# A change to a kernel

A Trainium2 kernel in raw Bass. Each change is traced through the code before it is run; then its result is given, and at the end why.

## The inputs

From the reference program:

~~~python
D_MODEL = 1024
BATCH = 1
SEQ = 512
DEPTH = 1
M_HEADS = 4
M_V_DIM = 128
M_QK_DIM = 64
M_CHUNK = 64
A_HEADS = 8
A_HEAD_DIM = 64
WINDOWS = (128, 512, 2048)
DILATIONS = (1, 4, 16)
ROT_DIM = A_HEAD_DIM // 4
ROPE_THETA = 500000.0
MIX_WIDTH = M_HEADS * M_V_DIM + A_HEADS * A_HEAD_DIM
IN_SPLITS = (M_HEADS * M_QK_DIM, M_HEADS * M_QK_DIM, M_HEADS * M_V_DIM, M_HEADS * M_V_DIM,
             4 * M_HEADS, A_HEADS * A_HEAD_DIM, A_HEADS * A_HEAD_DIM, A_HEADS * A_HEAD_DIM)
IN_COLS = sum(IN_SPLITS)
D_FF = 2816
N_MOD = 9
HALF_STEP = 0.5
EPS = 1e-6
NEG_INF = -1e30
DEPTH_2 = 2
RMS_EPS = 1e-6
LN_EPS = 1e-5
MIX_WIDTH_2 = D_MODEL
POOL_WIDTH = MIX_WIDTH_2 // 2
POOL_WINDOWS = (2, 4, 8, 16)
POOL_GROUPS = len(POOL_WINDOWS)
POOL_GROUP_DIM = POOL_WIDTH // POOL_GROUPS
SSM_WIDTH = MIX_WIDTH_2 - POOL_WIDTH
SSM_GROUP_DIM = 16
SSM_GROUPS = SSM_WIDTH // SSM_GROUP_DIM
SSM_STATE = 64
DT_MIN = 0.001
DT_MAX = 0.1
CONV_CHANNELS = D_MODEL
CONV_KERNEL = 31
def setup_inputs(seed=0):
    out = dict(first_inputs(seed))
    for name, value in second_inputs(seed + 1).items():
        if name != "x":
            out[name + "_2"] = value
    return out
def setup_inputs(seed=0):
    import zlib
    import numpy as np
    out = dict(_drawn_inputs(seed))
    spreads = {}
    factors = {'g_ffn1': 8.0,
     'g_mix': 7.428,
     'g_q': 8.0,
     'g_k': 8.0,
     'g_mh': 64.0,
     'g_ffn2': 8.0,
     'pool_scale_2': 3.244,
     'ssm_log_dt_2': 19.77,
     'ssm_a_re_2': 64.0,
     'ssm_a_im_2': 19.319,
     'ssm_b_re_2': 30.32,
     'ssm_b_im_2': 29.632,
     'ssm_c_re_2': 30.032,
     'ssm_c_im_2': 30.176,
     'conv_b_2': 4.371,
     'conv_ln_g_2': 2.742,
     'conv_ln_b_2': 8.0}
    for name, (base, spread) in spreads.items():
        noise = np.random.default_rng([zlib.crc32(name.encode()), seed]).standard_normal(out[name].shape)
        drawn = base * np.exp(spread * noise) if base else spread * noise
        out[name] = __import__('jax').numpy.asarray(drawn.astype(out[name].dtype))
    for name, factor in factors.items():
        out[name] = (out[name] * factor).astype(out[name].dtype)
    return out
~~~

## The kernel

This version passes the check below. Parts that the changes do not touch are left out, as marked.

~~~python
from contextlib import ExitStack
import numpy as np
import concourse.bass as bass
from concourse import mybir
F32 = mybir.dt.float32
F32R = mybir.dt.float32r
ALU = mybir.AluOpType
ACT = mybir.ActivationFunctionType
P = 128
S = 512
D = 1024
KT = D // P
ST = S // P
FF = 2816
HALF = FF // P // 2
# ... lines 16 to 23 left out
T_ODD = T_EOUT + KT
T_OOUT = T_ODD + 3 * KT
T_END = T_OOUT + KT
# ... lines 27 to 34 left out
MAGIC = 1.5 * 2 ** 23
TURN = [6.28125, 0.0019350051879882812, 3.019916050561733e-07]
EVEN_IN = 16
EVEN_TILES = [4, 5, 6, 7, 8, 0, 9, 1, 10, 2, 11, 3, 12, 13, 14, 15]
MAT = 8
# ... lines 40 to 46 stand in the diff
            + [("aq", t, 1552 + t * P) for t in range(4)] + [("ak", t, 2064 + t * P) for t in range(4)]
            + [("av", t, 2576 + t * P) for t in range(4)])
FIRST, LATER = 13, 12
MSTEPS = 8 * MH
PER_STEP = LATER * KT // MSTEPS
# ... lines 52 to 65 left out
def constants():
# ... lines 67 to 76 left out
    cos, sin = np.ones((DH, S), f), np.zeros((DH, S), f)
# ... lines 78 to 80 left out
    for base in (0, DH):
        for r in range(half):
            swap[base + half + r, base + r] = swap[base + r, base + half + r] = 1
    heads = np.kron(np.eye(2, dtype=f), np.ones((DH, DH), f))
# ... lines 85 to 91 left out
    return {"pool_edge": np.ascontiguousarray(np.broadcast_to(edge, (P, 4, 16))), "ident": np.eye(P, dtype=f), "ln_count": ln_count, "causal": causal,
            "rope_cos": np.tile(cos, (2, 1)), "rope_sin": np.tile(sin, (2, 1)),
            "swap": swap, "head_ones": heads, "strip": strip, "pick": pick}
def upto(eng, sem, value):
    if isinstance(value, int) and value <= 0:
        return
    eng.wait_ge(sem, value)
def rounds(eng, first, last, body, peel=False):
    if peel:
        body(first)
        first += 1
    if first < last:
        with eng.Fori(first, last) as i:
# ... lines 105 to 109 left out
def build_program(nc, a, out):
    ctx = ExitStack()
    with ctx:
        place = [(nc.sbuf_base + 31) // 32 * 32]
        at_of = {}
        def sb(name, shape, dt=F32):
# ... lines 116 to 118 left out
            at_of[name] = off
            return nc.alloc_sbuf_tensor_at(name, shape, dt, offset=off)
        def sem(name):
            return ctx.enter_context(nc.semaphore(name))
# ... lines 123 to 125 left out
        a_hi = sb("a_hi", [P, HALF * S], F32R)
        a_lo = sb("a_lo", [P, HALF * S], F32R)
# ... lines 128 to 130 left out
        ident = sb("ident", [P, P])
        ones = sb("ones", [P, P])
# ... lines 133 to 139 left out
        rs = sb("rs", [P, S])
        sq = sb("sq", [P, 2, S])
# ... lines 142 to 146 left out
        def region(start, size):
            at = [start]
            def put(name, shape, dt=F32):
                off = at[0]
                at[0] += (4 * int(np.prod(shape[1:])) + 31) // 32 * 32
                assert at[0] <= start + size, (name, at[0] - start - size)
                return nc.alloc_sbuf_tensor_at(name, shape, dt, offset=off)
            return put
        H_AT = at_of["h_hi"]
        put = region(arena, nc.sbuf_usable_end - arena)
# ... lines 157 to 166 left out
        put = region(at_of["a_hi"] + KT * S * 4, 3 * S * 4)
# ... lines 168 to 170 left out
        put = region(at_of["a_lo"] + KT * S * 4, 3 * S * 4)
# ... lines 172 to 186 left out
        put = region(at_of["a_hi"] + MH * S * 4, MH * S * 4)
        dg = put("dg", [P, 2, ST, P])
        p_m = put("p_m", [P, 2, S])
        put = region(at_of["a_lo"] + MH * S * 4, MH * S * 4)
        e_m = put("e_m", [P, 2, S])
        put = region(at_of["a_hi"], MH * S * 4)
        num_f = put("num_f", [P, MH, S])
        put = region(at_of["a_lo"], MH * S * 4)
# ... lines 195 to 197 left out
        den_r = rs[0:GR]
        put = region(H_AT, 2 * KT * S * 4)
# ... lines 200 to 203 left out
        put = region(arena, nc.sbuf_usable_end - arena)
# ... lines 205 to 222 left out
        wt_of = [wt_s[:, 0], wt_s[:, 1], sq[:, 0], sq[:, 1]]
        put = region(arena, nc.sbuf_usable_end - arena)
# ... lines 225 to 231 left out
        put = region(at_of["a_hi"] + 4 * S * 4, 3 * S * 4)
        pads = put("pads", [P, 2, 16 + S])
        put = region(at_of["a_hi"] + 7 * S * 4, 4 * S * 4)
        zs = put("zs", [P, 4, S])
        put = region(at_of["a_lo"] + 4 * S * 4, 7 * S * 4)
        uc = put("uc", [P, 4, 8, NC])
        pv = put("pv", [P, 2, 16 + S])
        zp = [sq[:, 0], sq[:, 1], tmp2[:, 0], tmp2[:, 1]]
        mag_c = mx[:, 0, 0:GP]
        mag_l = mx[:, 1, 0:GP]
        put = region(arena, nc.sbuf_usable_end - arena)
        cv = put("cv", [P, KT, S])
        zo = put("zo", [P, KT, S])
        gb = put("gb", [P, 2, TAPS - 1 + S])
        pacc = put("pacc", [P, 2, S])
        cw = put("cw", [P, KT, TAPS])
        tap_of = [tmp2[:, 0], tmp2[:, 1], sq[:, 0], sq[:, 1]]
        cw_rows = put("cw_rows", [TAPS, D])
# ... lines 250 to 255 stand in the diff
        ada_w = sb("ada_w", [P, KT, D])
        ada_acc = sb("ada_acc", [P, D])
        ada_acc1 = sb("ada_acc1", [P, D])
        rows = sb("rows", [P, P])
        rows2 = sb("rows2", [P, P])
        ps = [ctx.enter_context(nc.psum_tensor(f"ps{i}", [P, S], F32)) for i in range(8)]
# ... lines 262 to 302 left out
                                                         sem("yt_ready"), sem("yp_done"))
        y_ready, pw_self, win_ready = sem("y_ready"), sem("pw_self"), sem("win_ready")
        pd_ready, pool_mixed, pp_ready = sem("pd_ready"), sem("pool_mixed"), sem("pp_ready")
        yh_ready, yl_ready, glu_t, glu_read, gp_ready = (sem("yh_ready"), sem("yl_ready"), sem("glu_t"),
# ... lines 307 to 313 stand in the diff
        cn_ready, cs_ready, yo_ready, fin_ready = sem("cn_ready"), sem("cs_ready"), sem("yo_ready"), sem("fin_ready")
        out_t, out_copied, out_stored = sem("out_t"), [sem("out_copied0"), sem("out_copied1")], sem("out_stored")
        block = ctx.enter_context(nc.Block())
        def sublayer(sub):
# ... lines 318 to 327 left out
        def _(sp):
# ... lines 329 to 338 left out
            sp.dma_start(ident[:], a["ident"]).then_inc(const_in, 16)
# ... lines 340 to 382 left out
            for n in range(3 * KT):
                load(0, T_ODD + n, cols_of(a["odd_w_in_2"][0], [D, 0, 2 * D][n % 3] + n // 3 * P))
            for n in range(KT):
                load(0, T_OOUT + n, rows_of(a["odd_w_out_2"][0], n))
# ... lines 387 to 392 left out
        def _(pool):
            pool.memset(rows[:], 0.0).then_inc(zeroed, 1)
            pool.memset(ones[:], 1.0).then_inc(zeroed, 1)
            pool.memset(eps[:], EPS).then_inc(zeroed, 1)
            def ada_load(q, j, kt):
                upto(pool, ada_done, q * KT + (kt - KT + 1))
                pool.dma_start(ada_w[:, kt], a["w_ada"][0][kt * P:(kt + 1) * P, bass.ds(j * D, D)]) \
# ... lines 400 to 416 left out
            def set_up():
# ... lines 418 to 437 left out
                def link(ins):
                    count[0] += 1
                    ins.then_inc(pool_self, 1)
                    pool.wait_ge(pool_self, count[0])
# ... lines 442 to 498 left out
                for k in range(LEVELS):
                    if k == 0:
                        c_, s_ = bas[:, 9], bas[:, 8]
                    else:
# ... lines 503 to 505 left out
                        pool.tensor_tensor(w_r, t0, t1, ALU.subtract)
# ... lines 507 to 519 left out
                for k in range(LEVELS - STEP):
# ... lines 521 to 528 left out
                    pool.tensor_tensor(tab[:, 0, :, n:2 * n], of_c[0], of_c[1], ALU.subtract)
# ... lines 530 to 578 left out
                    windows(g)
            def odd_mixer():
                pool.wait_ge(mix_ready, 2 * KT)
                pool.dma_start(cw_rows[:], a["conv_w_2"][0]).then_inc(cw_in, 16)
                pool.memset(ln_eps[:], 1e-5)
# ... lines 584 to 590 stand in the diff
            set_up()
            even_mixer()
            odd_mixer()
        @block.scalar
        def _(act):
            act.wait_ge(cols_ready, 1)
            act.activation(cs[:], cols[:, C_C:C_C + KT], ACT.Silu).then_inc(silu_c, 1)
            def hi(i, c):
                act.wait_ge(w_loaded[c % RING], i * 16 + (c // RING + 1) * 16)
                upto(act, w_used, i * RING + (c - RING + 1))
                act.activation(w_hi[:, c % RING], w_in[:, c % RING], ACT.Copy).then_inc(w_hi_ready, 1)
            def square(n, kt):
                upto(act, sq_used, n * KT + kt - 1)
                act.activation(sq[:, kt % 2], xT[:, kt], ACT.Square).then_inc(sq_ready, 1)
            def norm_rs(n):
                act.preload_act_table_set("natural_log_exp_and_others")
                act.wait_ge(sq_used, (n + 1) * KT)
                act.activation(rs[:], ps[0][:], ACT.Ln, bias=eps[:], scale=1.0 / D).then_inc(ln_ready, 1)
                act.wait_ge(ln_ready, n + 1)
                act.activation(rs[:], rs[:], ACT.Exp, scale=-0.5).then_inc(rs_ready, 1)
            def modulate(m, shift):
                for kt in range(KT):
                    act.wait_ge(hn_ready, m * KT + kt + 1)
                    if shift is None:
                        act.activation(h_hi[:, kt], hn[kt % 4], ACT.Copy).then_inc(h_hi_ready, 1)
                    else:
                        act.activation(h_hi[:, kt], hn[kt % 4], ACT.Identity, bias=shift[:, kt:kt + 1]) \
                            .then_inc(h_hi_ready, 1)
            def ffn(n, norm_after, aside=None):
                for half in range(2):
                    t0, F0 = T_FFN[n] + half * 3 * HALF, (2 * n + half) * HALF
                    def hidden(i, f):
                        for j in range(2):
                            hi(i, t0 + 2 * f + 2 + j)
# ... lines 625 to 627 left out
                        act.activation(a_hi[:, bass.ds(i * (2 * S) + f * S, S)], tmp2[:, f % 2], ACT.Copy) \
# ... lines 629 to 636 left out
                    rounds(act, 0, 2, lambda i: [hi(i, t1 + 2 + j) for j in range(4)])
                    hi(0, t1 + 10)
                    hi(0, t1 + 11)
# ... lines 640 to 646 left out
                    hi(0, t1 + 12)
            for kt in range(KT + 1):
                if kt < KT:
                    act.wait_ge(x_t, kt + 1)
                    act.activation(xT[:, kt], ps[kt][:], ACT.Copy).then_inc(x_ready, 1)
# ... lines 652 to 655 left out
            for c in range(2):
                hi(0, c)
# ... lines 658 to 661 left out
            def take(n, qk, v):
                what, t, _ = IN_TILES[n]
                bank = ps[n % 4 if n < FIRST else n % 2]
                hi(0, T_MIX + n + 2)
                act.wait_ge(w_used, T_MIX + n + 1)
                if what == "mq":
                    act.activation(mq[:, t], bank[:], ACT.Copy).then_inc(proj_read, 1)
                elif what == "mk":
                    act.activation(mk[:, t], bank[:], ACT.Copy, scale=0.125).then_inc(proj_read, 1)
                elif what in ("aq", "ak"):
                    upto(act, qk_n, qk - 1)
                    act.activation(tmp[:, qk % 2], bank[:], ACT.Copy)
                    act.activation(tmp2[:, qk % 2], bank[:], ACT.Square).then_inc(proj_read, 1)
                elif what in ("mv", "av"):
                    upto(act, v_t, v - 1)
                    act.activation(sq[:, v % 2], bank[:], ACT.Copy).then_inc(proj_read, 1)
                elif what == "mo":
                    act.activation(mo[:, t], bank[:], ACT.Tanh, scale=0.5).then_inc(proj_read, 1)
            def project_posts():
                for n in range(FIRST):
                    take(n, 0, n - 5)
                    if n == 2:
# ... lines 684 to 686 left out
                        act.activation(e_g, e_g, ACT.Ln, bias=ones[0:GR, 0:1]).then_inc(lsig, 1)
                    if n == 4:
                        act.wait_ge(g_chain, 11)
                        act.activation(exp_m[:], fm_g, ACT.Exp, scale=-1.0).then_inc(em_ready, 1)
            def mlstm():
# ... lines 692 to 703 left out
                def keep_num(u):
                    act.wait_ge(p_used, 4 * u + 4)
                    act.activation(num_of[u], ps[6][:], ACT.Copy).then_inc(num_ready, 1)
                decay(0)
                for j in range(MSTEPS):
# ... lines 709 to 714 left out
                    for m in ends_at(j - 1):
                        if m < 8:
# ... lines 717 to 720 left out
                            act.activation(rs2[:, m % 2], rs2[:, m % 2], ACT.Exp, scale=-0.5).then_inc(qk_rs, 1)
                keep_num(2 * MH - 1)
            def head_part(s):
                h, part = divmod(s - TAIL - 2, 4)
                if part == 0 and 0 <= h < MH:
                    act.wait_ge(hm_ready, h + 1)
                    upto(act, hsum, h - 1)
                    act.activation(sq[:, h % 2], num_of[2 * h], ACT.Square).then_inc(hsq_ready, 1)
                if part == 1 and 0 <= h < MH:
                    act.wait_ge(hsum, h + 1)
                    act.activation(rs_of[h], ps[5][:], ACT.Ln, bias=eps[:], scale=1.0 / P).then_inc(hrs, 1)
                    act.wait_ge(hrs, 2 * h + 1)
                    act.activation(rs_of[h], rs_of[h], ACT.Exp, scale=-0.5).then_inc(hrs, 1)
                if part == 3 and 0 <= h < MH:
                    act.wait_ge(hy_ready, h + 1)
                    act.activation(a_hi[:, h * S:(h + 1) * S], tmp2[:, h % 2], ACT.Copy).then_inc(mix_hi, 1)
# ... lines 737 to 749 left out
            def pair_hi(i):
                act.wait_ge(pv_ready, 2 * i + 2)
                act.activation(a_hi[:, (MH + i) * S:(MH + i + 1) * S], ps[6 + i % 2][:], ACT.Copy).then_inc(mix_hi, 1)
            def copy_pt(eng, s):
# ... lines 754 to 756 left out
                eng.activation(pt_a[:, head % 2, :, (s % 4) * P:(s % 4 + 1) * P],
                               ps[3][:].rearrange("p (t q) -> p t q", q=P), ACT.Copy).then_inc(pt_ready[0], 1)
            def project_out(t0, x_before, norm_after):
                for n in range(KT):
                    if t0 + n + 2 < T_END:
                        hi(0, t0 + n + 2)
# ... lines 763 to 785 left out
            def even_mixer():
                for n in range(EVEN_IN):
                    hi(0, T_EVEN + n + 2)
                    t = (n - 7) // 2
                    if n == 7 + 2 * t and 0 <= t < 4:
                        act.wait_ge(yc_done, t + 1)
                        for m in range(2):
                            ins = act.activation(
                                uy[0:NC].rearrange("p (l g r h) -> p r g l h", l=L, g=4, r=2)[:, m],
                                ps[3 + m][0:NC, :].rearrange("p (g l h) -> p g l h", g=4, l=L), ACT.Copy)
# ... lines 796 to 798 left out
                    if n < 4:
# ... lines 800 to 802 left out
                        act.activation(us[:, n], bank, ACT.Copy).then_inc(even_read, 1)
                    elif n < 12 and n % 2 == 0:
                        act.activation(zp[(n - 4) // 2], bank, ACT.Silu).then_inc(even_read, 1)
                    elif n < 12:
# ... lines 807 to 809 left out
                        act.activation(pv[:, g % 2, 16:], bank, ACT.Copy).then_inc(even_read, 1)
# ... lines 811 to 813 left out
                    if 0 <= t < 4:
                        act.wait_ge(uc_done, t + 1)
                        act.activation(uc[:, t].rearrange("p g c -> p (g c)"), ps[5][:], ACT.Copy).then_inc(uc_ready, 1)
                    t = n - 1
                    if 0 <= t < 4:
                        act.wait_ge(ut_done, t + 1)
                        for m in range(2):
                            ins = act.activation(
                                uy[0:NC].rearrange("p (g d h) -> p d g h", g=8, d=L)[:, 4 * m:4 * m + 4],
                                ps[3 + m][0:NC, :].rearrange("p (d g h) -> p d g h", d=4, g=8), ACT.Copy)
# ... lines 824 to 829 left out
                for q in range(4):
                    hi(0, T_GLU + q + 2)
                    act.wait_ge(w_used, T_GLU + q // 2 * 2 + 2)
                    upto(act, glu_read, q - 1)
                    act.activation(tmp[:, q % 2], ps[[6, 7, 2, 3][q]][:], ACT.Tanh, scale=0.5).then_inc(glu_t, 1)
                    act.wait_ge(gp_ready, q + 1)
                    act.activation(a_hi[:, (4 + q) * S:(5 + q) * S], tmp2[:, q % 2], ACT.Copy).then_inc(mix_hi, 1)
            def pool_hi(g):
                act.wait_ge(pp_ready, g + 1)
                act.activation(a_hi[:, g * S:(g + 1) * S], zp[g], ACT.Copy).then_inc(mix_hi, 1)
            def y_hi(t):
                act.wait_ge(w_used, T_GLU)
                act.wait_ge(y_ready, t + 1)
                act.activation(h_hi[:, t], us[:, t], ACT.Copy).then_inc(yh_ready, 1)
            def odd_mixer():
                for n in range(3 * KT):
                    hi(0, T_ODD + n + 2)
# ... lines 847 to 849 left out
                        act.wait_ge(h_ready, 5 * KT)
                    if n % 3 == 0:
                        upto(act, g_ready, t - 1)
                        act.activation(tmp[:, t % 2], ps[n % 4][:], ACT.Tanh, scale=0.5).then_inc(odd_read, 1)
# ... lines 854 to 876 stand in the diff
                        act.wait_ge(cn_ready, t + 1)
                        upto(act, yo_ready, t - 1)
                        act.activation(tmp[:, t % 2], cv[:, t], ACT.Silu, scale=cols[:, LN_G + t:LN_G + t + 1],
                                       bias=cols[:, LN_B + t:LN_B + t + 1]).then_inc(cs_ready, 1)
# ... lines 881 to 888 stand in the diff
            def first_tap(t):
                act.wait_ge(g_ready, t + 1)
                upto(act, cv_ready, t - 1)
                act.activation(pacc[:, t % 2], gb[:, t % 2, 0:S], ACT.Identity, scale=cw[:, t, 0:1],
                               bias=cols[:, CONV_B + t:CONV_B + t + 1]).then_inc(tap_ready, 1)
# ... lines 894 to 911 left out
            for st in range(ST):
                act.wait_ge(out_t, KT)
                act.activation(o_rows[:, st, 0:S], ps[2 * st][:], ACT.Copy).then_inc(out_copied[0], 1)
        @block.vector
        def _(dve):
            chain = [0]
            def link(ins):
                chain[0] += 1
                ins.then_inc(dve_self, 1)
                dve.wait_ge(dve_self, chain[0])
# ... lines 922 to 925 left out
            def lo(i, c):
                dve.wait_ge(w_hi_ready, i * RING + (c + 1))
                dve.tensor_tensor(w_lo[:, c % RING], w_in[:, c % RING], w_hi[:, c % RING].bitcast(F32),
                                  ALU.subtract).then_inc(w_split, 1)
            def ada_add(q, kt):
                acc = ada_sum_of(q)
                dve.wait_ge(ada_in[kt], q * 16 + 16)
                if kt == 0:
                    if not (isinstance(q, int) and q < 2):
                        dve.wait_ge(ada_sum, q)
                    dve.tensor_scalar(acc, ada_w[:, 0], cs[:, 0:1], None, ALU.mult).then_inc(ada_done, 1)
                else:
                    dve.wait_ge(ada_done, q * KT + kt)
                    dve.scalar_tensor_tensor(acc, ada_w[:, kt], cs[:, kt:kt + 1], acc,
# ... lines 940 to 948 left out
            def modulate(n, m, scale, shift):
                dve.wait_ge(rs_ready, n + 1)
                for kt in range(KT + 2):
                    if kt < KT:
                        if kt >= 4:
                            dve.wait_ge(h_ready, m * KT + kt - 3)
                        dve.scalar_tensor_tensor(hn[kt % 4], xT[:, kt], scale[:, kt:kt + 1], rs[:],
                                                 ALU.mult, ALU.mult).then_inc(hn_ready, 1)
                    if kt >= 2:
                        j = kt - 2
                        dve.wait_ge(h_hi_ready, m * KT + j + 1)
                        dve.scalar_tensor_tensor(h_lo[:, j], hn[j % 4], 0.0 if shift is None else shift[:, j:j + 1],
                                                 h_hi[:, j].bitcast(F32), ALU.add, ALU.subtract).then_inc(h_ready, 1)
            def ffn(n, sub, ada, aside=None):
                for half in range(2):
                    t0, F0 = T_FFN[n] + half * 3 * HALF, (2 * n + half) * HALF
                    def hidden(i, f, q=None):
                        for j in range(2):
                            lo(i, t0 + 2 * f + 2 + j)
# ... lines 968 to 976 left out
                        dve.tensor_tensor(a_lo[:, at], tmp2[:, f % 2], a_hi[:, at].bitcast(F32), ALU.subtract) \
# ... lines 978 to 1080 left out
            def gates_2():
                dve.wait_ge(lsig, 2)
                dve.scalar_tensor_tensor(lf_g, z_g, 0.0, e_g, ALU.min, ALU.subtract).then_inc(g_chain, 1)
# ... lines 1084 to 1092 left out
                dve.tensor_tensor(gval[:], li_g, f_g, ALU.subtract).then_inc(g_chain, 1)
# ... lines 1094 to 1147 left out
            def head_part(s):
# ... lines 1149 to 1158 left out
                if part == 2 and 1 <= h <= MH:
                    g = h - 1
                    dve.wait_ge(mix_hi, HI_HEAD[g])
                    dve.tensor_tensor(a_lo[:, g * S:(g + 1) * S], tmp2[:, g % 2],
                                      a_hi[:, g * S:(g + 1) * S].bitcast(F32), ALU.subtract).then_inc(mix_ready, 1)
# ... lines 1164 to 1222 left out
            def set_up(half, at):
# ... lines 1224 to 1246 left out
                if (half, at) == (0, 4):
# ... lines 1248 to 1260 left out
                    link(dve.tensor_tensor(b(16), b(16), b(18), ALU.subtract))
# ... lines 1262 to 1273 left out
            def even_mixer():
                p1, p2 = (tmp[:, j].rearrange("p (r x) -> p r x", r=2) for j in range(2))
                def states(t):
# ... lines 1277 to 1285 left out
                    link(dve.tensor_tensor(p1[:, 1], p1[:, 1], p2[:, 0], ALU.subtract))
# ... lines 1287 to 1296 left out
                    dve.tensor_tensor(x_re, z1[0], z2[1], ALU.subtract)
# ... lines 1298 to 1305 left out
                def y_lo(t):
                    dve.wait_ge(yh_ready, t + 1)
                    dve.tensor_tensor(h_lo[:, t], us[:, t], h_hi[:, t].bitcast(F32), ALU.subtract).then_inc(yl_ready, 1)
                for n in range(GP + 2):
                    if n < EVEN_IN:
                        lo(0, T_EVEN + n + 2)
# ... lines 1312 to 1317 left out
                    if n in (7, 9, 11, 13):
                        g = (n - 7) // 2
                        dve.wait_ge(win_ready, g + 1)
                        dve.scalar_tensor_tensor(pv[:, g % 2, 16:], pads[:, g % 2, 16:], 0.5 ** (g + 1),
                                                 pv[:, g % 2, 16:], ALU.mult, ALU.subtract).then_inc(pd_ready, 1)
# ... lines 1323 to 1327 left out
                    if n in (11, 13, 15, 17):
# ... lines 1329 to 1331 left out
                        dve.tensor_tensor(a_lo[:, at], zp[g], a_hi[:, at].bitcast(F32), ALU.subtract) \
# ... lines 1333 to 1335 left out
                for q in range(4):
                    lo(0, T_GLU + q + 2)
# ... lines 1338 to 1347 left out
                    dve.tensor_tensor(a_lo[:, at], tmp2[:, q % 2], a_hi[:, at].bitcast(F32), ALU.subtract) \
                        .then_inc(mix_ready, 1)
            def odd_mixer():
                dve.wait_ge(cw_t, 1)
                dve.wait_ge(mix_ready, 2 * KT)
                dve.tensor_scalar(cw[:], ps[5][:, 0:KT * 32].rearrange("p (t k) -> p t k", k=32)[:, :, 0:TAPS],
# ... lines 1354 to 1404 stand in the diff
                        dve.tensor_tensor(zo[:, t - 1], tmp[:, (t - 1) % 2], zo[:, t - 1], ALU.mult).then_inc(yo_ready, 1)
                    if t >= 2:
                        dve.wait_ge(mix_hi, 2 * KT + t - 1)
                        at = slice((t - 2) * S, (t - 1) * S)
                        dve.tensor_tensor(a_lo[:, at], zo[:, t - 2], a_hi[:, at].bitcast(F32), ALU.subtract) \
                            .then_inc(mix_ready, 1)
                    if t >= 3 and T_OOUT + t + 1 < T_END:
                        lo(0, T_OOUT + t + 1)
# ... lines 1413 to 1415 left out
            for kt in range(KT):
                dve.wait_ge(x_new, X_FIN)
                dve.scalar_tensor_tensor(xT[:, kt], xT[:, kt], cols[:, G_FINAL + kt:G_FINAL + kt + 1], rs[:],
# ... lines 1419 to 1431 left out
            for kt in range(KT):
                dve.scalar_tensor_tensor(xT[:, kt], xT[:, kt], cols[:, G_LAST + kt:G_LAST + kt + 1], rs[:],
# ... lines 1434 to 1438 left out
        def _(pe):
            pe.wait_ge(const_in, 16 * (len(ROWS) + 4 + 1 + 2))
            pe.wait_ge(zeroed, 3)
            pe.transpose(ps[0][:, 0:N_COLS], rows[0:N_COLS, :], ident[0:N_COLS, 0:N_COLS]).then_inc(cols_t, 1)
            pe.transpose(ps[1][:, 0:72], rows2[0:72, :], ident[0:72, 0:72]).then_inc(cols_t, 1)
            pe.wait_ge(x_in, 16)
            pe.wait_ge(cols_ready, 2)
            for kt in range(KT):
                for st in range(ST):
                    mm = pe.transpose(ps[kt][:, st * P:(st + 1) * P], x_rows[:, st, kt * P:(kt + 1) * P], ident[:])
                mm.then_inc(x_t, 1)
            def norm_sum(n, kt):
                pe.wait_ge(sq_ready, n * KT + kt + 1)
                pe.matmul(ps[0][:], ones[:], sq[:, kt % 2], start=(kt == 0), stop=(kt == KT - 1)) \
                    .then_inc(sq_used, 1)
            def ada_reduce(q):
                pe.wait_ge(ada_done, q * KT + KT)
                upto(pe, mod_ready, q)
                for nt in range(KT):
                    mm = pe.matmul(ps[7][:, nt:nt + 1], ada_sum_of(q)[:, nt * P:(nt + 1) * P], ones[:, 0:1],
# ... lines 1459 to 1570 left out
            def spread(bank, row, src):
                return pe.matmul(bank, ident[0:GR, row:row + 1].to_broadcast([GR, P]), src, start=True, stop=True)
            def mlstm():
                steps = [(u, st, a0, a1) for u in range(2 * MH) for st, a0, a1 in SPANS[u % 2]]
                def scores(j):
                    u, st, a0, a1 = steps[j]
                    h, off = u // 2, u // 2 % 2 * DH
                    if j % 4 == 0:
# ... lines 1579 to 1583 left out
                        spread(ps[3][:], u % 2 * 32 + h, neg_m[:]).then_inc(bm_ready, 1)
# ... lines 1585 to 1632 left out
            def attention():
# ... lines 1634 to 1655 left out
                def head_part(s):
                    h, part = divmod(s - TAIL, 4)
                    if part == 0 and 0 <= h < MH:
                        pe.wait_ge(den_ready, 1)
                        upto(pe, hrs, 2 * h - 1)
                        spread(ps[5][:], h, den_r).then_inc(br_ready, 1)
                    if part == 1 and 0 <= h < MH:
                        pe.wait_ge(br_used, h + 1)
                        spread(ps[5][:], 32 + h, den_r).then_inc(br_ready, 1)
                    if part == 3 and 0 <= h < MH:
                        pe.wait_ge(hsq_ready, h + 1)
                        pe.matmul(ps[5][:], ones[:], sq[:, h % 2], start=True, stop=True).then_inc(hsum, 1)
# ... lines 1668 to 1697 left out
            def set_up(half, at):
# ... lines 1699 to 1707 left out
                if half == 1 and at < 4:
# ... lines 1709 to 1714 left out
                    for ri in range(2):
                        for q in range(4):
                            mm = pe.transpose(ps[b0 + ri][:, q * P:(q + 1) * P], xm[:, t % 2, ri * 4 + q], ident[:])
# ... lines 1718 to 1725 left out
            def even_mixer():
                def rows_by_chunk(t):
                    pe.wait_ge(even_read, t + 1)
                    for d in range(L):
                        mm = pe.transpose(ps[3 + d // 4][0:NC, d % 4 * P:(d % 4 + 1) * P],
                                          us[:, t].rearrange("p (c l) -> p l c", l=L)[:, L - 1 - d], ident[:])
                    mm.then_inc(ut_done, 1)
                def chunk_columns(t):
                    pe.wait_ge(ut_ready, t + 1)
                    upto(pe, uc_ready, t)
                    for g in range(8):
                        mm = pe.transpose(ps[5][:, g * NC:(g + 1) * NC], uy[0:NC, g * P:(g + 1) * P], ident[0:NC, 0:NC])
# ... lines 1738 to 1767 left out
                def columns_back(t):
                    pe.wait_ge(yt_ready, t + 1)
                    upto(pe, y_ready, t)
                    for l in range(L):
                        mm = pe.transpose(ps[5][:, l * NC:(l + 1) * NC],
                                          uy[0:NC, l * P:(l + 1) * P], ident[0:NC, 0:NC])
# ... lines 1774 to 1797 left out
                for q in range(4):
                    c = T_GLU + q
                    pe.wait_ge(w_split, c + 1)
                    for m in range(2):
                        for k in range(4):
                            if q == 0:
                                pe.wait_ge(yl_ready, k + 1)
                            bank = ps[[4, 6, 0, 2][q] + m][:]
                            pe.matmul(bank, w_hi[:, c % RING, 2 * k + m], h_hi[:, k], start=(k == 0), stop=False)
                            pe.matmul(bank, w_hi[:, c % RING, 2 * k + m], h_lo[:, k], start=False, stop=False)
# ... lines 1808 to 1815 stand in the diff
                    mm = pe.transpose(ps[5][:, t * 32:t * 32 + TAPS], cw_rows[:, t * P:(t + 1) * P],
                                      ident[0:TAPS, 0:TAPS])
                mm.then_inc(cw_t, 1)
                for n in range(3 * KT):
                    if n == 0:
                        pe.wait_ge(rs_ready, N_ODD + 1)
                        project_pair(T_ODD, 4 * KT)
                    upto(pe, odd_read, n - 3 - (n - 1) // 3)
# ... lines 1824 to 1836 stand in the diff
                    pe.wait_ge(mix_ready, mixed + j + 1)
                    for n in range(KT):
                        mm = three(ps[n][:], (t0 + j) % RING, n, a_hi[:, j * S:(j + 1) * S],
                                   a_lo[:, j * S:(j + 1) * S], j == 0, False)
# ... lines 1841 to 1843 left out
                for n in range(KT):
                    for j in range(KT - 3, KT):
                        mm = three(ps[n][:], (t0 + j) % RING, n, a_hi[:, j * S:(j + 1) * S],
                                   a_lo[:, j * S:(j + 1) * S], False, j == KT - 1)
# ... lines 1848 to 1868 left out
            project_out_by_rows(T_OOUT, 2 * KT, N_LAST)
            for kt in range(KT):
                pe.wait_ge(fin_ready, kt + 1)
                for st in range(ST):
                    mm = pe.transpose(ps[2 * st + kt // 4][:, kt % 4 * P:(kt % 4 + 1) * P],
                                      xT[:, kt, st * P:(st + 1) * P], ident[:])
# ... lines 1875 to 1880 left out
def kernel(**inputs):
# ... lines 1882 to 1889 left out
    out = nc.dram_tensor("out", (1, S, D), F32, kind="ExternalOutput").ap()
# ... lines 1891 to 1893 left out
~~~

## The check

Each version is built for the chip and then run in the instruction-level simulator with its race detector on. The run must end, and the outputs must be finite and agree with the reference within bounds. A version can fail by a data race, a semaphore race, a deadlock, NaN or inf, wrong values, a read of memory that it has not written, or a refusal by the build. The simulator fills memory that was never written with NaN and refuses most reads of bytes that still belong to an earlier tile. The race detector takes semaphore waits and drains, with what follows from them, as order. Queue order serves between TensorE's matmuls and transposes, except in the row-tile case below; on another engine it does not order a compute instruction's write after an earlier compute instruction's read, whatever the distance. It also counts as data races, when nothing orders them, two engines on one PSUM bank and 32-partition quadrant, reads included; two matmuls from different row tiles of one tiling mode into one bank and quadrant; and two Pool instructions in which different Q7 cores both read or both write the same 16 partitions, the cores being counted from each operand's start partition. A wait on an engine's compute instruction covers its earlier compute instructions. Most reads of SBUF or PSUM bytes last written under another tensor's name are refused, padding included.

## Change 1, to the kernel above

~~~diff
--- before.py
+++ after.py
@@ -40,7 +40,12 @@
 SEC = 3
 GLU_TILES = [0, 2, 1, 3]
 TAPS = 31
-POOL_TAPS = 13
+PE_TAPS = [0] * 6 + [8, 9]
+POOL_TAPS = [13] * 6 + [11, 8]
+DVE_TAPS = [TAPS - 1 - p - q for p, q in zip(POOL_TAPS, PE_TAPS)]
+PE_OF = [(t, 1 + POOL_TAPS[t] + j) for t in range(8) for j in range(PE_TAPS[t])]
+def of_tiles(taps, t):
+    return sum(taps[:t])
 MH, AH, DH = 4, 8, 64
 IN_TILES = ([("gates", 0, 1536)] + [("mq", t, t * P) for t in range(2)] + [("mk", t, 256 + t * P) for t in range(2)]
             + [("mv", t, 512 + t * P) for t in range(4)] + [("mo", t, 1024 + t * P) for t in range(4)]
@@ -250,6 +255,11 @@
         ln_eps = put("ln_eps", [P, 1])
         put = region(arena, nc.sbuf_usable_end - arena)
         o_rows = put("o_rows", [P, ST, D])
+        put = region(at_of["a_lo"] + 2 * S * 4, 6 * S * 4)
+        dgc = put("dgc", [P, sum(PE_TAPS), P])
+        put = region(at_of["a_hi"] + KT * S * 4, 3 * S * 4)
+        lsq = put("lsq", [P, 2, S])
+        m0n = put("m0n", [P, S])
         mats_d = nc.dram_tensor("mats_d", [4, P, SEC, MAT * P], F32).ap()
         put = region(at_of["a_hi"], HALF * S * 4)
         x_rows = put("x_rows", [P, ST, D])
@@ -307,7 +317,7 @@
                                                          sem("glu_read"), sem("gp_ready"))
         cw_in, cw_t, cw_ready, odd_zero = sem("cw_in"), sem("cw_t"), sem("cw_ready"), sem("odd_zero")
         tap_ready, g_ready, odd_read, pool_tap = sem("tap_ready"), sem("g_ready"), sem("odd_read"), sem("pool_tap")
-        tap_prod = sem("tap_prod")
+        tap_prod, dgc_ready, pe_tap, m0_ready = sem("tap_prod"), sem("dgc_ready"), sem("pe_tap"), sem("m0_ready")
         cv_ready, tap_done, mean_sum, cc_ready = sem("cv_ready"), sem("tap_done"), sem("mean_sum"), sem("cc_ready")
         out_done = sem("out_done")
         cq_ready, var_sum, lr_ready = sem("cq_ready"), sem("var_sum"), sem("lr_ready")
@@ -584,7 +594,7 @@
                 pool.memset(gb[:, :, 0:TAPS - 1], 0.0).then_inc(odd_zero, 1)
                 for t in range(KT):
                     pool.wait_ge(tap_ready, t + 1)
-                    for m in range(t * POOL_TAPS, (t + 1) * POOL_TAPS):
+                    for m in range(of_tiles(POOL_TAPS, t), of_tiles(POOL_TAPS, t + 1)):
                         upto(pool, pool_tap, m)
                         pool.wait_ge(tap_prod, m + 1)
                         pool.tensor_tensor(pacc[:, t % 2], pacc[:, t % 2], tap_of[m % 4], ALU.add).then_inc(pool_tap, 1)
@@ -854,23 +864,36 @@
                     if n % 3 == 2:
                         act.activation(zo[:, t], ps[n % 4][:], ACT.Silu).then_inc(odd_read, 1)
                         first_tap(t)
-                    for k in range(*[(4, 9), (9, POOL_TAPS), (0, 4)][n % 3]):
-                        if n >= 2:
-                            tap(n // 3 - (n % 3 < 2), k)
-                for k in range(4, POOL_TAPS):
+                    if n == 9:
+                        act.wait_ge(mean_sum, 1)
+                        act.activation(m0n[:], ps[6][:], ACT.Copy, scale=-1.0 / P).then_inc(m0_ready, 1)
+                    for u in range(KT - 2):
+                        if n == (10 + u if u < 2 else 3 * u + 7):
+                            square_of(u)
+                    if n >= 2:
+                        u = n // 3 - (n % 3 < 2)
+                        for k in range(*[(4, 9), (9, POOL_TAPS[u]), (0, 4)][n % 3]):
+                            tap(u, k)
+                    if 6 <= n < 6 + len(PE_OF) // 2 + 1:
+                        act.wait_ge(cw_ready, 1)
+                        for m in range(2 * (n - 6), min(2 * (n - 6) + 2, len(PE_OF))):
+                            u, k = PE_OF[m]
+                            act.activation(dgc[:, m], ident[:], ACT.Copy, scale=cw[:, u, k:k + 1]).then_inc(dgc_ready, 1)
+                for k in range(4, POOL_TAPS[KT - 1]):
                     tap(KT - 1, k)
-                act.wait_ge(pool_tap, KT * POOL_TAPS)
-                for t in range(KT):
-                    act.wait_ge(cc_ready, t + 1)
-                    upto(act, var_sum, t - 1)
-                    act.activation(sq[:, t % 2], cv[:, t], ACT.Square).then_inc(cq_ready, 1)
-                act.wait_ge(var_sum, KT)
-                act.activation(rs[:], ps[7][:], ACT.Ln, bias=ln_eps[:], scale=1.0 / D).then_inc(lr_ready, 1)
-                act.wait_ge(lr_ready, 1)
+                square_of(KT - 2)
+                for n in range(2):
+                    hi(0, T_OOUT + 2 + n)
+                act.preload_act_table_set("natural_log_exp_and_others")
+                square_of(KT - 1)
+                act.wait_ge(mean_sum, 1 + KT)
+                act.wait_ge(var_sum, KT - 1)
+                act.activation(lsq[:, 0], ps[6][:], ACT.Square, scale=1.0 / D).then_inc(lr_ready, 1)
+                act.wait_ge(lr_ready, 2)
+                act.activation(rs[:], lsq[:, 0], ACT.Ln, bias=ln_eps[:]).then_inc(lr_ready, 1)
+                act.wait_ge(lr_ready, 3)
                 act.activation(rs[:], rs[:], ACT.Exp, scale=-0.5).then_inc(lr_ready, 1)
                 for t in range(KT + 1):
-                    if t < 2:
-                        hi(0, T_OOUT + 2 + t)
                     if t >= 3 and T_OOUT + t + 1 < T_END:
                         hi(0, T_OOUT + t + 1)
                     if t < KT:
@@ -881,8 +904,12 @@
                     if t >= 1:
                         act.wait_ge(yo_ready, t)
                         act.activation(a_hi[:, (t - 1) * S:t * S], zo[:, t - 1], ACT.Copy).then_inc(mix_hi, 1)
+            def square_of(t):
+                act.wait_ge(cc_ready if t < 2 else cv_ready, t + 1)
+                upto(act, var_sum, t - 1)
+                act.activation(lsq[:, t % 2], cv[:, t], ACT.Square).then_inc(cq_ready, 1)
             def tap(t, k):
-                m = t * POOL_TAPS + k
+                m = of_tiles(POOL_TAPS, t) + k
                 upto(act, pool_tap, m - 3)
                 act.activation(tap_of[m % 4], gb[:, t % 2, 1 + k:1 + k + S], ACT.Copy, scale=cw[:, t, 1 + k:2 + k]) \
                     .then_inc(tap_prod, 1)
@@ -1354,51 +1381,75 @@
                                   0.5, None, ALU.mult).then_inc(cw_ready, 1)
                 dve.wait_ge(cw_ready, 1)
                 dve.wait_ge(odd_zero, 1)
-                first = 1 + POOL_TAPS
-                left = TAPS - first
-                def taps(t, begin, end):
+                def taps(t, third):
+                    first = TAPS - DVE_TAPS[t]
+                    base = of_tiles(DVE_TAPS, t)
                     dve.wait_ge(g_ready, t + 1)
-                    for k in range(begin, end):
+                    for k in range(first + third * DVE_TAPS[t] // 3, first + (third + 1) * DVE_TAPS[t] // 3):
                         acc = ps[4 + (k - first) % 2][:]
-                        upto(dve, tap_done, t * left + (k - first) - 1)
+                        upto(dve, tap_done, base + (k - first) - 1)
                         if k < first + 2:
                             upto(dve, cv_ready, t)
+                        if k == first and t >= 2:
+                            dve.wait_ge(m0_ready, 1)
+                            dve.scalar_tensor_tensor(acc, gb[:, t % 2, k:k + S], cw[:, t, k:k + 1], m0n[:],
+                                                     ALU.mult, ALU.add).then_inc(tap_done, 1)
+                        elif k < first + 2:
                             dve.tensor_scalar(acc, gb[:, t % 2, k:k + S], cw[:, t, k:k + 1], None, ALU.mult) \
                                 .then_inc(tap_done, 1)
                         else:
                             dve.scalar_tensor_tensor(acc, gb[:, t % 2, k:k + S], cw[:, t, k:k + 1], acc,
                                                      ALU.mult, ALU.add).then_inc(tap_done, 1)
                 def merge(t):
-                    dve.wait_ge(tap_done, (t + 1) * left)
-                    dve.wait_ge(pool_tap, (t + 1) * POOL_TAPS)
-                    link(dve.tensor_tensor(cv[:, t], pacc[:, t % 2], ps[4][:], ALU.add))
-                    dve.tensor_tensor(cv[:, t], cv[:, t], ps[5][:], ALU.add).then_inc(cv_ready, 1)
-                cut = [first, first + left // 3, first + 2 * left // 3, TAPS]
+                    dve.wait_ge(tap_done, of_tiles(DVE_TAPS, t + 1))
+                    if PE_TAPS[t]:
+                        dve.wait_ge(pool_tap, of_tiles(POOL_TAPS, t + 1))
+                        dve.wait_ge(pe_tap, t - 5)
+                        link(dve.tensor_tensor(cv[:, t], pacc[:, t % 2], ps[t - 6][:], ALU.add))
+                        link(dve.tensor_tensor(cv[:, t], cv[:, t], ps[4][:], ALU.add))
+                        dve.tensor_tensor(cv[:, t], cv[:, t], ps[5][:], ALU.add).then_inc(cv_ready, 1)
+                    else:
+                        dve.wait_ge(pool_tap, of_tiles(POOL_TAPS, t + 1))
+                        link(dve.tensor_tensor(cv[:, t], pacc[:, t % 2], ps[4][:], ALU.add))
+                        dve.tensor_tensor(cv[:, t], cv[:, t], ps[5][:], ALU.add).then_inc(cv_ready, 1)
+                def centre(t):
+                    dve.wait_ge(cv_ready, t + 1)
+                    dve.wait_ge(m0_ready, 1)
+                    dve.tensor_tensor(cv[:, t], cv[:, t], m0n[:], ALU.add).then_inc(cc_ready, 1)
                 for n in range(3 * KT + 3):
                     if n < 3 * KT:
                         lo(0, T_ODD + n + 2)
                     t = n // 3
                     if n % 3 == 0 and t >= 2:
                         merge(t - 2)
+                    if n == 9:
+                        centre(0)
+                        centre(1)
                     if n % 3 == 1 and n < 3 * KT:
                         dve.wait_ge(w_used, T_ODD + n + 1)
                         dve.wait_ge(odd_read, 2 * t + 1)
-                        upto(dve, tap_done, (t - 1) * left)
-                        upto(dve, tap_prod, (t - 1) * POOL_TAPS)
+                        upto(dve, tap_done, of_tiles(DVE_TAPS, t - 1))
+                        upto(dve, tap_prod, of_tiles(POOL_TAPS, t - 1))
                         dve.scalar_tensor_tensor(gb[:, t % 2, TAPS - 1:], tmp[:, t % 2], 1.0, ps[n % 4][:],
                                                  ALU.add, ALU.mult).then_inc(g_ready, 1)
                     if t:
-                        taps(t - 1, cut[n % 3], cut[n % 3 + 1])
+                        taps(t - 1, n % 3)
                 merge(KT - 1)
-                dve.wait_ge(mean_sum, KT)
-                for t in range(KT):
-                    dve.scalar_tensor_tensor(cv[:, t], ps[6][:], -1.0 / D, cv[:, t], ALU.mult, ALU.add) \
-                        .then_inc(cc_ready, 1)
-                dve.wait_ge(lr_ready, 2)
+                for n in range(2):
+                    lo(0, T_OOUT + 2 + n)
+                def deviate(t):
+                    dve.wait_ge(cv_ready, KT)
+                    return dve.scalar_tensor_tensor(cv[:, t], ps[6][:], -1.0 / D, cv[:, t], ALU.mult, ALU.add)
+                dve.wait_ge(lr_ready, 1)
+                dve.wait_ge(var_sum, KT)
+                dve.scalar_tensor_tensor(lsq[:, 0], ps[7][:], 1.0 / D, lsq[:, 0], ALU.mult, ALU.subtract).then_inc(lr_ready, 1)
+                for t in range(2):
+                    link(deviate(t))
+                dve.wait_ge(lr_ready, 4)
                 for t in range(KT + 2):
-                    if t < 2:
-                        lo(0, T_OOUT + 2 + t)
                     if t < KT:
+                        if t >= 2:
+                            link(deviate(t))
                         dve.tensor_tensor(cv[:, t], cv[:, t], rs[:], ALU.mult).then_inc(cn_ready, 1)
                     if 1 <= t <= KT:
                         dve.wait_ge(cs_ready, t)
@@ -1808,8 +1859,23 @@
                             mm = pe.matmul(bank, w_lo[:, c % RING, 2 * k + m], h_hi[:, k], start=False, stop=(k == 3))
                     mm.then_inc(w_used, 1)
             def odd_mixer():
+                def spread(t):
+                    pe.wait_ge(cq_ready, t + 1)
+                    pe.matmul(ps[7][:], ones[:], lsq[:, t % 2], start=(t == 0), stop=(t == KT - 1)).then_inc(var_sum, 1)
+                def pe_taps(t):
+                    first = of_tiles(PE_TAPS, t)
+                    pe.wait_ge(g_ready, t + 1)
+                    pe.wait_ge(dgc_ready, first + PE_TAPS[t])
+                    pe.wait_ge(odd_read, 2 * KT - 2 + t - 6)
+                    for j in range(PE_TAPS[t]):
+                        k = PE_OF[first + j][1]
+                        mm = pe.matmul(ps[t - 6][:], dgc[:, first + j], gb[:, t % 2, k:k + S],
+                                       start=(j == 0), stop=(j == PE_TAPS[t] - 1))
+                    mm.then_inc(pe_tap, 1)
                 def mean(t):
-                    pe.wait_ge(cv_ready, t + 1)
+                    if t == 0:
+                        pe.wait_ge(m0_ready, 1)
+                    pe.wait_ge(cc_ready if t < 2 else cv_ready, t + 1)
                     pe.matmul(ps[6][:], ones[:], cv[:, t], start=(t == 0), stop=(t == KT - 1)).then_inc(mean_sum, 1)
                 pe.wait_ge(cw_in, 16)
                 for t in range(KT):
@@ -1824,13 +1890,25 @@
                     upto(pe, g_ready, (n - 4 + 2) // 3)
                     if n >= 2:
                         project(0, T_ODD + n, n % 4)
-                    if n % 3 == 2 and n > 6:
+                    if n == 8:
+                        pe.wait_ge(cv_ready, 1)
+                        pe.matmul(ps[6][:], ones[:], cv[:, 0], start=True, stop=True).then_inc(mean_sum, 1)
+                    if n == 11:
+                        mean(0)
+                    if n % 3 == 2 and n >= 11:
                         mean(n // 3 - 2)
+                    if n == 12:
+                        spread(0)
+                    if n % 3 == 0 and n >= 12:
+                        spread(n // 3 - 3)
+                    if n == 3 * KT - 2:
+                        pe_taps(KT - 2)
+                spread(KT - 3)
+                pe_taps(KT - 1)
                 mean(KT - 2)
+                spread(KT - 2)
                 mean(KT - 1)
-                for t in range(KT):
-                    pe.wait_ge(cq_ready, t + 1)
-                    pe.matmul(ps[7][:], ones[:], sq[:, t % 2], start=(t == 0), stop=(t == KT - 1)).then_inc(var_sum, 1)
+                spread(KT - 1)
             def project_out_by_rows(t0, mixed, norm_after):
                 for j in range(KT - 3):
                     pe.wait_ge(w_split, t0 + j + 1)
~~~

### Trace

1. The diff, hunk by hunk.
- Constants: per-tile tap counts, `PE_OF`, `of_tiles`.
- Space: `dgc` over `a_lo` from tile 2; `lsq`, `m0n` over `a_hi` from tile 8.
- Semaphores: `dgc_ready`, `pe_tap`, `m0_ready`.
- Pool: tap indices through `of_tiles`.
- ACT: `m0n` from ps[6], `square_of`, diagonal weights in `dgc`, a new variance chain on `lr_ready` (1 to 4).
- DVE: `m0n` folded into the first tap, `centre`, four-input `merge` for tiles 6 and 7, `deviate` reading ps[6] inside the last loop.
- PE: `pe_taps` into ps[0] and ps[1], an extra `mean_sum`, interleaved `mean` and `spread`.

2. Tap cover. `DVE_TAPS` is 17 for tiles 0-5, then 30-11-8=11 and 30-8-9=13. Tile 6: ACT's first tap 0, products 1-11, PE 12-19, DVE 20-30. Tile 7: 0, 1-8, 9-17, 18-30. Each tap occurs once. ACT's ranges for tile 6 run (0,4), (4,9), (9,11) at n=20,21,22; tile 7 gets (0,4) at n=23 and (4,8) after the loop. The counts reach `of_tiles`.

3. Space. `dgc` takes 17*128*4=8704 bytes of 12288; `lsq` plus `m0n` take 3*S*4, exactly the region. Each is written under its own name before being read. Some other tenants of `a_hi` tile 8 onward are in lines left out.

4. Are all `dgc` blocks written? n=6..14 covers m=0..16, each after `cw_ready`. `pe_taps(6)` waits for 8, `pe_taps(7)` for 17. The F32 operands sit in SBUF and the output in PSUM, which is legal. The PE reads end before DVE writes `a_lo` tile 2, since `merge` waits on `pe_tap`.

5. Does ps[0] still hold projection 20 when `pe_taps(6)` starts at n=22? It waits `odd_read` 2*8-2+0=14, which is the Silu read of n=20. For ps[1] the wait is 15, the Tanh of n=21. Projection 23 goes to ps[3]. Nothing overlaps here.

6. The provisional mean. PE at n=8 waits `cv_ready` 1 (DVE n=6) and sums into ps[6]; ACT at n=9 waits `mean_sum` 1, writes `m0n`, raises `m0_ready`. DVE at n=9 waits for it and centres tiles 0 and 1; later tiles receive `m0n` in their first tap. `mean(0)` at n=11 waits `m0_ready` before restarting ps[6], so ACT's read is over.

7. Could the new waits form a cycle? `square_of` runs at n=10,11,13,16,19,22. `spread(2)` at n=15 needs ACT's n=13, which needs `cv_ready` 3 (DVE n=12) and `var_sum` 1 (PE n=12). `spread(4)` at n=21 needs ACT n=19, which needs `cv_ready` 5 (DVE n=18) and `var_sum` 3 (PE n=15). `spread(5)` needs ACT n=22, needing `cv_ready` 6 (DVE n=21) and `var_sum` 4 (PE n=18). `pe_taps(7)` follows, then merge(7). Every dependency points backward.

8. Accumulators and `gb`. In `taps`, k waits `base + (k - first) - 1`, which covers k-2, the last user of its bank. Tile t overwrites `gb[t % 2]` after `of_tiles(DVE_TAPS, t - 1)` and `of_tiles(POOL_TAPS, t - 1)`, covering tile t-2. PE reads only tiles 6 and 7, whose buffers get no further write.

9. Variance chain. ACT waits `mean_sum` 9 (1+8) and `var_sum` 7, so `spread(6)` has finished reading `lsq[:, 0]`; Square raises `lr_ready` to 1. DVE waits 1 and `var_sum` 8 and raises it to 2; Ln gives 3, Exp 4. DVE's first two `deviate` calls read ps[6] after ACT's only late read of it. The mean of the squares less mean² on shifted data is algebraically right.

10. Who rewrites ps[6] after that? The old text computed all eight centred tiles from ps[6] before the normalisation loop. Now tiles 0 and 1 are done ahead, while tiles 2 to 7 do `link(deviate(t))` inside `for t in range(KT + 2)`, each reading `ps[6][:]`.

By hand on DVE: t=0 and t=1 multiply by `rs`; t=2 runs deviate(2), the multiply, `yo_ready`, then under `t >= 2` writes `a_lo` tile 0 and raises `mix_ready` to 17. t=3 then reads ps[6] in deviate(3), and the last such read comes at t=7.

11. Does PE wait for t=7? `project_out_by_rows(T_OOUT, 2 * KT, N_LAST)` at j=0 waits `w_split` t0+1 and `pe.wait_ge(mix_ready, mixed + j + 1)`, that is 17. Then `for n in range(KT)` issues `three(ps[n][:], ..., j == 0, False)`; n=6 targets ps[6] with a starting matmul. `mix_ready` 17 is raised at DVE's t=2, so it covers deviate(2) and earlier only.

12. Can something else order it? The `w_split` value for T_OOUT was reached before the last loop: DVE even does tiles T_OOUT+2 and +3 ahead of it. The waits at j=0 appear on adjoining lines and name no count from t=7. The body of `three` is left out, but it is handed no tile count of this loop. DVE's `link` waits only on `dve_self`. So deviate(3) through deviate(7) are unordered with PE's start on ps[6]. The Trainium skill's PSUM page says a TensorE write and a VectorE access to one bank and quadrant at once raise `PSUM_COLLISION`, reads included, and that guarding goes by bank.

13. The same loop for other banks: ps[7] is last read by DVE before `lr_ready` 2, ps[0] and ps[1] in the merges, ps[4] and ps[5] likewise. All precede `mix_ready` 17, leaving ps[6] as the exposed one.

14. Weighing. Tap counts, new buffers and the interleaving hold. The PE start on ps[6] after `mix_ready` 17 has no order with five later DVE reads of the mean. The missing order exists on every schedule, and later tiles might also take a projection partial as their mean. The detector should report the unordered access first, ahead of any value comparison. The forecast is a data race on ps[6].

Verdict before the run: it fails with a data race (chance of passing: 4 in 100).

### Result

The version deadlocked.

~~~text
DeadlockException: Deadlock detected!
simulate(): machine quiescent with 45 timeline(s) still parked — deadlock:
  core 0 I-12063: parked on SemWait { wait: SyncWait { sync_type: semaphore, id: 105, ant_name: Some("w_split"), wait_mode: sem_ge_imm, wait_value: Some(198), wait_reg: None }, receive_overhead_ns: 29 }
  core 0 I-1208
~~~

## Trying a fix

The message, cut after its first entry, shows a wait for `w_split` at 198. `lo` alone is printed raising it, so DVE is stuck; tile 197 is likely `T_ODD + 4`, due from DVE at n=2. At n=1, t is 0 and the changed lines call `of_tiles(DVE_TAPS, t - 1)`. `taps[:-1]` drops only the last entry, so DVE waits for `tap_done` 113, and would then wait for `tap_prod` 89, before the first `g_ready`. The old products were negative and `upto` skipped them. A negative index must give zero; clamping inside `of_tiles` cures both callers. Steps 10 to 12 name a second fault behind it: PE restarts ps[6] while `deviate(3)` to `deviate(7)` still read it. Those reads must precede `mix_ready` 17.

~~~diff
--- before.py
+++ after.py
@@ -46,5 +46,5 @@
 PE_OF = [(t, 1 + POOL_TAPS[t] + j) for t in range(8) for j in range(PE_TAPS[t])]
 def of_tiles(taps, t):
-    return sum(taps[:t])
+    return sum(taps[:max(t, 0)])
 MH, AH, DH = 4, 8, 64
 IN_TILES = ([("gates", 0, 1536)] + [("mq", t, t * P) for t in range(2)] + [("mk", t, 256 + t * P) for t in range(2)]
@@ -1444,11 +1444,9 @@
                 dve.wait_ge(var_sum, KT)
                 dve.scalar_tensor_tensor(lsq[:, 0], ps[7][:], 1.0 / D, lsq[:, 0], ALU.mult, ALU.subtract).then_inc(lr_ready, 1)
-                for t in range(2):
+                for t in range(KT):
                     link(deviate(t))
                 dve.wait_ge(lr_ready, 4)
                 for t in range(KT + 2):
                     if t < KT:
-                        if t >= 2:
-                            link(deviate(t))
                         dve.tensor_tensor(cv[:, t], cv[:, t], rs[:], ALU.mult).then_inc(cn_ready, 1)
                     if 1 <= t <= KT:
~~~

At t=0 both waits become zero and are skipped; every other index keeps its sum. All eight `deviate` calls now finish before the loop that raises `mix_ready` 17, so the start on ps[6] follows them. They run after `lr_ready` 1 and `var_sum` 8, when the squares and sums of `cv` are read. The number of `link` calls is unchanged and no space is added. A fault in left-out lines remains the main risk; a pass is likely. Chance of passing: 80 in 100.

The patched version passed the check.

The pass confirms that the clamp ends the deadlock; the patched version was not run on a chip. No run reported a race on ps[6], and neither hunk was tested alone, so the need for the second rests on the trace. That hunk gives up the interleaving of six `deviate` calls with the last loop, `deviate(2)` among them, which `mix_ready` 17 already covered. Guarding both callers would also mend the first fault. Tile 197 rests on left-out lines.

## Why change 1 failed

The deciding rule is Python slicing together with `upto` in the code: a negative bound counts from the end, and only a count of 0 or less is dropped. DVE itself raises `tap_done`, and only in `taps`, which starts at n=3, so its wait at n=1 finds the count at 0. A chip would hang too, since DVE waits on a count only its own later instructions can raise; the Trainium skill's hang page lists unsatisfiable waits as a cause (not run).

The trace in hindsight. Step 8 failed: it took "Tile t overwrites `gb[t % 2]` after `of_tiles(DVE_TAPS, t - 1)`" as covering tile t-2, without running t=0. Step 2 checked the tap lists but not the helper at its smallest argument, and step 7's "Every dependency points backward" looked only at middle and last trips, never at the first.

The `ps[6]` finding of steps 10 to 12 follows from the printed waits, but it lies after the hang, so step 14 was wrong to place it first, and wrong that "the interleaving" holds. No run reached it unmended. The patched version does not have it: every `deviate` is issued and waited for through `link` before the last loop, so DVE has finished reading the bank when it raises `mix_ready` 17.

To carry over. When a product such as `(t - 1) * left` in a wait is replaced by a prefix sum over a slice, evaluate it at the first trip: a negative bound counts from the end and can turn a skipped wait into one that cannot be met.
